# A change to a kernel

A Trainium2 kernel in raw Bass. Each change is traced through the code before it is run; then its result is given, and at the end why.

## The inputs

From the reference program:

~~~python
D_MODEL = 1024
BATCH = 1
SEQ = 256
DEPTH = 2
CHUNK = 64
EPS = 1e-6
ROPE_BASE = 10000.0
RET_HEADS = 4
RET_DIM = 128
RET_VDIM = 128
ATT_HEADS = 8
ATT_DIM = 64
ATT_LEFT_CHUNKS = 8
REL_CLIP = 128
REL_SIZE = CHUNK - 1 + REL_CLIP + 1
SB_HEADS = 16
SB_DIM = 64
SB_BLOCK = 128
N_EXPERTS = 16
N_GROUPS = 4
TOP_K = 2
D_EXPERT = 512
N_EVEN = (DEPTH + 1) // 2
N_ODD = DEPTH // 2
RET_W = RET_HEADS * RET_DIM
RET_VW = RET_HEADS * RET_VDIM
ATT_W = ATT_HEADS * ATT_DIM
EVEN_IN = 2 * RET_W + 2 * RET_VW + 3 * ATT_W
EVEN_MIX = RET_VW + ATT_W
EVEN_SPLITS = (RET_W, 2 * RET_W, 2 * RET_W + RET_VW, 2 * RET_W + 2 * RET_VW,
               2 * RET_W + 2 * RET_VW + ATT_W, 2 * RET_W + 2 * RET_VW + 2 * ATT_W)
SB_W = SB_HEADS * SB_DIM
ODD_IN = 3 * SB_W
HEAD_DIM = 64
N_A_LAYERS = DEPTH // 2
N_B_LAYERS = DEPTH - N_A_LAYERS
MEM_LEN = 256
MEM_HEADS = 4
MEM_W = MEM_HEADS * HEAD_DIM
RWKV_HEADS = (D_MODEL - MEM_W) // HEAD_DIM
RWKV_W = RWKV_HEADS * HEAD_DIM
BLOCK = 128
def setup_inputs(seed=0):
    out = dict(first_inputs(seed))
    for name, value in second_inputs(seed + 1).items():
        if name != "x":
            out[name + "_2"] = value
    return out
def setup_inputs(seed=0):
    import zlib
    import numpy as np
    out = dict(_drawn_inputs(seed))
    spreads = {}
    factors = {'att_q_norm_g': 8.0,
     'att_k_norm_g': 3.64,
     'ffn_pre_norm_2': 4.765,
     'mix_norm_2': 3.517,
     'ffn_post_norm_2': 5.769,
     'mem_norm_2': 8.0,
     'mem_q_norm_2': 8.0,
     'mem_k_norm_2': 8.0,
     'a_w_up_2': 5.368,
     'a_a0_2': 3.176,
     'a_kk_scale_2': 64.0,
     'a_k_a_2': 6.016,
     'a_lnx_g_2': 52.633,
     'a_lnx_b_2': 64.0,
     'b_q_norm_2': 8.0,
     'kv_norm_2': 22.355,
     'kv_k_norm_2': 21.697,
     'rel_bias_2': 17.36}
    for name, (base, spread) in spreads.items():
        noise = np.random.default_rng([zlib.crc32(name.encode()), seed]).standard_normal(out[name].shape)
        drawn = base * np.exp(spread * noise) if base else spread * noise
        out[name] = __import__('jax').numpy.asarray(drawn.astype(out[name].dtype))
    for name, factor in factors.items():
        out[name] = (out[name] * factor).astype(out[name].dtype)
    return out
~~~

## The kernel

This version passes the check below. Parts that the changes do not touch are left out, as marked.

~~~python
import math
from contextlib import ExitStack
import numpy as np
import concourse.bass as bass
from concourse import mybir
F32 = mybir.dt.float32
F32R = mybir.dt.float32r
I32 = mybir.dt.int32
ALU = mybir.AluOpType
ACT = mybir.ActivationFunctionType
AX = mybir.AxisListType
NRAW = 7
# ... lines 13 to 15 left out
RE, RF = 0.3, 0.3
# ... lines 17 to 28 left out
    def __init__(self, name):
        self.name = name
        self.us = 0.0
        self.columns = 0.0
        self.place = None
# ... lines 34 to 50 left out
    def activation(self, out, src, *args, **kw):
        return self.some(count(src))
    def tensor_reduce(self, out, src, *args, **kw):
        return self.some(count(src))
    def tensor_tensor(self, out, *args, **kw):
        return self.some(count(out))
    def tensor_scalar(self, out, *args, **kw):
        return self.some(count(out), 0.5)
# ... lines 59 to 62 left out
    def __init__(self, name):
        self.name = name
        self.under = ""
        self.counts = {"": 0}
        self.front = 0
        self.ops = []
        self.us = 0.0
        self.when = {}
        self.latest = 0.0
        self.ticks = {}
# ... lines 73 to 92 left out
    def do(self, fn, *after, back=False):
        u = self.under
        self.counts[u] = n = self.counts.get(u, 0) + 1
        if self.when is not None:
            self.when[self.name + u, n] = t = self.estimate(fn, after)
            if not back:
                self.latest = max(self.latest, t)
        if not back and not u:
            self.front = n
        self.ops.append(("op", (self.name + u, fn), flat(after)))
        return (self.name + u, n)
# ... lines 104 to 129 left out
def emit(e, name, ops, sems, known):
    for kind, what, toks in ops:
# ... lines 132 to 161 left out
def until(over):
    while not over():
        yield
# ... lines 165 to 182 left out
        return sum(len(l.ops) for l in K.lanes)
# ... lines 184 to 194 left out
        K.rot = streams[i][1]
# ... lines 196 to 210 left out
def bc(ap, axis, n):
    a = ap.unsqueeze(axis)
    shape = list(a.shape)
    shape[axis] = n
    return a.broadcast_to(shape)
COLS = {}
def _cols():
    at = 0
# ... lines 219 to 227 left out
    at = 0
# ... lines 229 to 235 left out
    def __init__(self, n, srcs, raw, hi, lo):
        self.n = n
        self.srcs = srcs
        self.K = srcs[0].shape[0] // 128
        self.N = srcs[0].shape[1]
        self.one = self.K * self.N
        self.size = self.one * len(srcs)
        self.raw_all, self.hi_all, self.lo_all = (r[:, 0:self.size] if r is not None else None for r in (raw, hi, lo))
        self.ready = []
        self.due = 0.0
# ... lines 246 to 248 left out
    def raw(self, k, a, b, part=0):
# ... lines 250 to 255 left out
    def __init__(self, n):
        super().__init__([[] for _ in range(n)])
        self.held = set()
        self.turn = list(range(n))
# ... lines 260 to 262 left out
    def claim(self, turn=None):
        turn = self.turn if turn is None else turn
        i = next(i for i in turn if i not in self.held)
        turn.remove(i)
        turn.append(i)
        self.held.add(i)
        return i
class Guess:
    def __init__(self, K):
        self.K = K
        self.seen = 0
        self.came, self.free = {-1: 0.0}, {}
        self.pieces = []
        self.size = {}
    def arrive(self, k):
        free = self.free.get(k - len(self.K.ring), 0.0)
# ... lines 279 to 290 left out
    def cut(self, early=False):
        K = self.K
# ... lines 293 to 301 left out
        K.act.us = max(K.act.us, self.came[k]) + 0.1 + n / 1200
        K.lows.us = max(K.lows.us, K.act.us + 0.14) + 0.1 + n / (960 if K.lows is K.dve else 450)
# ... lines 304 to 314 left out
class Core:
# ... lines 316 to 319 left out
        self.early = None
# ... lines 321 to 340 left out
        self.bfree = Places(8)
        self.rot = [4, 5, 6, 7]
        self.smfree = Places(4)
        self.tf = {"f": [], "h": [], "l": []}
    def ps(self, b):
        return self.m["ps"][:, 512 * b:512 * b + 512]
    def con(self, name):
        a, n = CONS[name]
        return self.m["con"][:, a:a + n]
    def col(self, name, i=0, n=1):
        a, _ = COLS[name]
        return self.m["col"][:, a + i:a + i + n]
    def ar(self, at, n):
        return self.m["ar"][:, at:at + n]
    def bank(self):
        return self.bfree.claim(self.rot)
    def fence(self):
        return [l.over() for l in (self.pe, self.act, self.dve, self.pool)]
    def ld(self, key, out, src, *after, lane=None):
        return (lane or self.sp).dma(key, self.counts, out, src, *after)
# ... lines 361 to 382 left out
    def cut_piece(self):
        c, i = self.pieces.pop(0)
        free = self.split_free[c.half]
        s = slice(i * c.size // 2, (i + 1) * c.size // 2)
        h = self.act.do(lambda e: e.activation(c.hi_all[:, s], c.raw_all[:, s], ACT.Copy), c.came, free, back=True)
        lo = self.lows.do(lambda e: e.tensor_tensor(c.lo_all[:, s], c.raw_all[:, s], c.hi_all[:, s], ALU.subtract), h, c.came, free, back=True)
# ... lines 389 to 392 left out
    def done(self, c, tok):
# ... lines 394 to 400 left out
        c.over = True
# ... lines 402 to 404 left out
        for i, (slot, tok) in enumerate(self.slots):
# ... lines 406 to 408 left out
    def borrow(self, slots):
        self.borrowed |= set(slots)
        self.ring = tuple(i for i in range(NRAW) if i not in self.borrowed)
        if self.dry:
            return []
        toks = [t for s, t in self.slots if s in slots]
        assert len(toks) == len(slots), (self.slots, slots)
        return toks
# ... lines 417 to 429 left out
        assert not self.pieces and all(c is None or c.over for c in self.last_of)
# ... lines 431 to 446 left out
    def pump(self):
        go = not self.dry
        while go:
# ... lines 450 to 452 left out
            if got:
                slot, free = got
                srcs, split, _ = self.plan[n]
                raw = self.slot_mem(slot)
# ... lines 457 to 462 left out
                else:
                    c = Chunk(n, srcs, raw, None, None)
                c.slot, c.over, c.since = slot, False, self.mms
                self.chunks[n] = c
                for j, src in enumerate(srcs):
                    c.came = self.ld(f"raw{slot}", c.raw_all[:, j * c.one:(j + 1) * c.one].rearrange("p (k n) -> p k n", n=c.N),
# ... lines 469 to 472 left out
            if n < self.issued and n <= self.taken + self.ahead:
# ... lines 474 to 476 left out
                    go = True
                elif not self.wide and (c.prev is None or c.prev.over):
                    self.pieces += [(c, 0), (c, 1)]
                    self.cut += 1
                    go = True
    ada = None
    def mm(self, seq, *after):
        def fn(e):
            for o, l, r, a, b in seq:
                i = e.matmul(o, l, r, start=a, stop=b)
            return i
        self.mms += 1
        if self.pieces and self.mms - self.pieces[0][0].since >= LAG:
            self.cut_piece()
        if self.dry:
            self.guess.cut(early=True)
        return self.pe.do(fn, *after)
    def tp(self, seq, *after):
        eye = self.con("eye")
        def fn(e):
            for o, i in seq:
                p = i.shape[0]
                x = e.transpose(o, i, eye[0:p, 0:p])
            return x
        return self.pe.do(fn, *after)
    def rsqrt(self, src, scale, eps, *after, slot=None):
        n = src.shape[-1]
        self.smslot = self.smfree.claim() if slot is None else slot
        at = 128 * self.smslot
        sm = self.m["sm"]
        v, y, a, b = (sm[:, at + i * 32:at + i * 32 + n] for i in range(4))
        d = self.dve
        free = self.smfree[at // 128]
        t = d.do(lambda e: e.tensor_scalar(v, src, scale, eps, ALU.mult, ALU.add), after, free)
        t = d.do(lambda e: e.tensor_scalar(y.bitcast(I32), v.bitcast(I32), -0.5, 1597463007.0, ALU.mult, ALU.add), t)
        for _ in range(3):
            t = d.do(lambda e: e.scalar_tensor_tensor(a, y, -0.5, y, ALU.mult, ALU.mult), t)
            t = d.do(lambda e: e.tensor_tensor(b, a, v, ALU.mult), t)
            t = d.do(lambda e: e.scalar_tensor_tensor(y, b, 1.5, y, ALU.add, ALU.mult), t)
        return y, t
    def rsqrt_pool(self, src, scale, low, *after, slot=None):
        n = src.shape[-1]
        self.smslot = self.smfree.claim() if slot is None else slot
        at = 128 * self.smslot
        sm = self.m["sm"]
        v, y, a = (sm[:, at + i * 32:at + i * 32 + n] for i in range(3))
        free = self.smfree[at // 128]
        t = self.dve.do(lambda e: e.tensor_scalar(v, src, scale, low[0], ALU.mult, low[1]), after, free)
        first = t
        p = self.pool
        t = p.do(lambda e: e.tensor_scalar(y.bitcast(I32), v.bitcast(I32), -0.5, 1597463007.0, ALU.mult, ALU.add), t)
        for _ in range(3):
# ... lines 529 to 532 left out
        return y, t, first
    def row_stats(self, x, xtok, junk, jfree, pool=False):
        slot = self.smfree.claim()
        ss = self.m["ss"][:, slot * 2:slot * 2 + 2]
        ts = None
        for b in range(2):
            ts = self.act.do(lambda e, b=b: e.activation(junk, x[:, b, :], ACT.Square, accum_out=ss[:, b:b + 1]),
                             xtok[b], jfree, self.smfree[slot], ts)
        if pool:
            return self.rsqrt_pool(ss, 1.0 / 1024, (1e-6, ALU.add), ts, slot=slot)[0:2]
        return self.rsqrt(ss, 1.0 / 1024, 1e-6, ts, slot=slot)
# ... lines 544 to 555 left out
    def make_ht(self, *args, **kw):
        return run_all(self.making_ht(*args, **kw))
    def making_ht(self, x, xtok, scale, shift=None, split=True, nk=8, tok=None, early=False):
        m = self.m
        hf, hh, hl = (m[n][:, :].rearrange("p (k n) -> p k n", k=8) for n in ("htf", "hth", "htl"))
# ... lines 561 to 569 left out
        turned = {}
        if early:
# ... lines 572 to 574 left out
            scale, shift, tok = scale()
        for kp in range(nk // 2):
            b, t = turned.get(kp) or turn(kp)
            p = self.ps(b)
            low = []
# ... lines 580 to 610 left out
def ffn(K, norm, w_in, w_out, early=None):
    m = K.m
    X = m["x"]
    F = w_in.shape[1] // 2
    S = F // 256
    fence = K.quiet = K.fence()
    K.rot = [4, 5, 6, 7]
    junk = K.ar(0, 1024)
    diag = K.ar(1024, 256)
    R = K.ar(1280, 256)
    G = [K.ar(1536 + 512 * i, 512) for i in range(2)]
    V = [K.ar(2560 + 512 * i, 512) for i in range(2)]
    AH = [m["ah"][:, 512 * i:512 * i + 512] for i in range(2)]
    AL = [m["al"][:, 512 * i:512 * i + 512] for i in range(2)]
    _, ht = K.make_ht(X, K.xtok, norm)
    st = {}
    def stats():
        r, t = K.row_stats(X, K.xtok, junk, fence)
        st["half"] = K.m["ss"][:, 8:10]
        ds = [K.dve.do(lambda e, b=b: e.tensor_scalar(diag[:, 128 * b:128 * b + 128], K.con("eye"), r[:, b:b + 1], None, ALU.mult),
                       t, fence, K.ready) for b in range(2)]
        th = K.dve.do(lambda e: e.tensor_scalar(st["half"], r, 0.5, None, ALU.mult), t, fence)
        K.smfree[K.smslot] = [th]
        st["th"] = th
        return ds
# ... lines 636 to 640 left out
        K.bfree[b] = [st["R"]]
# ... lines 642 to 653 left out
    gfree, vfree, afree = [[fence]] * 2, [[fence]] * 2, [[fence]] * 2
# ... lines 655 to 657 left out
    for s in range(S + 1):
# ... lines 659 to 662 left out
        if s < S:
            c = K.take(w_in[:, 256 * s:256 * s + 256], True)
            gb, tg = w_in_part(c, s)
# ... lines 666 to 703 left out
    for half in range(2):
        for tb in range(2):
            xs = X[:, tb, 512 * half:512 * half + 512]
            b = tb * 2 + half
            t = K.dve.do(lambda e, xs=xs, b=b, tb=tb: e.scalar_tensor_tensor(xs, K.ps(b), st["half"][:, tb:tb + 1], xs, ALU.mult, ALU.add),
                         last[tb, half], st["th"])
# ... lines 710 to 712 left out
    def __init__(self, K, bank):
        self.K, self.bank = K, bank
        self.todo = [(l, g, k) for l in range(2) for g in range(3) for k in range(8)]
        self.got = {}
        m = K.m
        ca = m["ca"]
        t = K.act.do(lambda e: e.activation(m["ss"][:, 8:16], K.col("c", 0, 8), ACT.Silu), K.ready)
        self.ca = K.dve.do(lambda e: e.tensor_copy(ca[:, :].rearrange("p (k r) -> p k r", r=32), bc(m["ss"][:, 8:16], 2, 32)), t)
        self.free = None
    def step(self, n=1):
        K = self.K
        m = K.m
        for _ in range(n):
# ... lines 726 to 737 left out
        K = self.K
# ... lines 739 to 744 left out
        at = 16 * (3 * l + g)
        src = p.rearrange("p (c j r) -> p j c r", c=4, j=4)[:, :, :, 0:1].rearrange("p j c r -> p j (c r)")
        t = K.dve.do(lambda e: e.tensor_tensor(m["mod"][:, at:at + 16].rearrange("p (j c) -> p j c", j=4), src,
                                               K.col("adb", at, 16).rearrange("p (j c) -> p j c", j=4), ALU.add), t, K.ready)
        K.bfree[self.bank] = [t]
# ... lines 750 to 753 left out
        at = 16 * (3 * l + i // 2) + 8 * (i % 2)
        return self.K.m["mod"][:, at:at + 8], self.got[l, i // 2]
    def affine(self, l, which):
        K = self.K
# ... lines 758 to 764 left out
        K = self.K
# ... lines 766 to 768 left out
        toks = []
# ... lines 770 to 772 left out
            q = K.act.do(lambda e, h=h, b=b: e.activation(K.m["gb"][:, 512 * h:512 * h + 512], K.ps(b), ACT.Copy), q, K.gbfree)
# ... lines 774 to 778 left out
    slot = K.smfree.claim()
# ... lines 780 to 785 left out
    K.smfree[slot] = got
    return got
def proj(*args):
    return run_all(projecting(*args))
# ... lines 790 to 808 left out
    def __init__(self, K, src, ht, hi=None, lo=None):
        self.K, self.src, self.ht = K, src, ht
        self.hi, self.lo = hi or K.hi, lo or K.lo
        self.parts = src.shape[0] // 256
        self.toks = {}
        self.begun = 0
    def part(self, c):
        K, ht = self.K, self.ht
        w = K.take(self.src[256 * c:256 * c + 256, :], True)
        yield w.due
        first, last = self.begun == 0, self.begun == self.parts - 1
        self.begun += 1
        for half in range(2):
# ... lines 822 to 833 left out
        for half in range(2):
            for tb in range(2):
                do(tb, half, self.K.ps(tb * 2 + half), self.toks[tb, half])
        self.K.tf = {n: [self.toks[1, 1]] for n in "fhl"}
# ... lines 838 to 852 left out
        K.xtok[tb][half] = [t]
        K.gbfree = [t]
    add_gated.last = [None, None]
    return apply
def head_norming(K, T, n, sq, dim, eps, tok, free):
    t = K.act.do(lambda e: e.activation(sq, T, ACT.Square), tok, free)
    yield
    slot = K.smfree.claim()
    s = K.m["hn"][:, 32 * slot:32 * slot + n]
    s_ = s if len(T.shape) == 3 else s.rearrange("p (b n) -> p b n", b=T.shape[1])
    t = K.dve.do(lambda e: e.tensor_reduce(s_, sq, AX.X, ALU.add), t, K.smfree[slot])
    r, t, _ = K.rsqrt_pool(s, 1.0 / dim, (eps, ALU.add), t, slot=slot)
    yield
    r = r if len(T.shape) == 3 else r.rearrange("p (b n) -> p b n", b=T.shape[1])
    t = K.dve.do(lambda e: e.tensor_tensor(T, T, bc(r, len(T.shape) - 1, dim), ALU.mult), t)
    K.smfree[slot] = [t]
    return t
def head_norm(K, T, n, sq, dim, eps, tok, free):
    t = K.act.do(lambda e: e.activation(sq, T, ACT.Square), tok, free)
    slot = K.smfree.claim()
    s = K.m["hn"][:, 32 * slot:32 * slot + n]
    t = K.dve.do(lambda e: e.tensor_reduce(s, sq, AX.X, ALU.add), t, K.smfree[slot])
    r, t = K.rsqrt(s, 1.0 / dim, eps, t, slot=slot)
    t = K.dve.do(lambda e: e.tensor_tensor(T, T, bc(r, 2, dim), ALU.mult), t)
    K.smfree[K.smslot] = [t]
    return t
def pair_t(K, T, pairs, dst, scale, tok, free):
    toks = []
    for p0 in range(0, pairs, 2):
        m = min(2, pairs - p0)
        b = K.bank()
        p = K.ps(b)
        t = K.tp([(p[:, 256 * j + 128 * tb:256 * j + 128 * tb + 128], T[:, tb, 128 * (p0 + j):128 * (p0 + j) + 128])
                  for j in range(m) for tb in range(2)], tok, K.bfree[b])
        d = dst[:, 256 * p0:256 * (p0 + m)]
        t = K.act.do(lambda e, d=d, p=p, m=m: e.activation(d, p[:, 0:256 * m], ACT.Copy, scale=scale), t, free)
        K.bfree[b] = [t]
        toks += [t] * m
    return toks
def pair_bd(K, T, pairs, dst, scale, tok, free):
    toks = []
# ... lines 894 to 905 left out
        K.bfree[b] = [t]
# ... lines 907 to 909 left out
    def __init__(self, K, q, kb, v, negbias, causal, P, T, stat, toks, free):
        self.K, self.q, self.kb, self.v, self.negbias, self.P, self.T, self.stat, self.toks = K, q, kb, v, negbias, P, T, stat, toks
        self.n0 = 128 if causal else 256
        self.blocks = [(0, 0), (1, 0), (1, 1)] if causal else [(0, 0), (1, 0), (0, 1), (1, 1)]
        self.free = free
        self.pfree, self.tfree = [free] * len(P), [free] * len(T)
        self.ex, self.sc, self.tt = {}, {}, {}
# ... lines 917 to 921 left out
        K, n0 = self.K, self.n0
# ... lines 923 to 929 left out
        for ib, x, o, col in self.parts(p)[2:] + self.parts(p)[:2]:
# ... lines 931 to 942 left out
        toks = []
        for d, ib, src, o, col in todo:
# ... lines 945 to 955 left out
        K = self.K
# ... lines 957 to 959 left out
        for j, (_, _, o, _) in enumerate(self.parts(p)):
            d = K.dve.do(lambda e, o=o, w=weights[:, j:j + 1]: e.tensor_scalar(o, o, w, None, ALU.mult), tok, self.ex[p])
        self.sc[p] = [d]
    def turned(self, p, j=None):
        K = self.K
        j = p % len(self.T) if j is None else j
        T = self.T[j]
        at = {(ib, x): o for ib, x, o, _ in self.parts(p)}
# ... lines 968 to 985 left out
        T = self.T[j]
        n = 128 * len(self.blocks)
        seq = []
        for jb in range(2):
# ... lines 990 to 998 left out
        K = self.K
        b = K.bank()
        t = self.products(p, K.ps(b)[:, 0:256], K.bfree[b])
        K.bfree[b] = [done(p, K.ps(b)[:, 0:256], t)]
# ... lines 1003 to 1017 left out
def to_halves(K, k0, free, ready):
    def done(p, ps, t):
        k = k0 + p
        h, l = K.hi(k, 0, 256), K.lo(k, 0, 256)
        a = K.act.do(lambda e: e.activation(h, ps, ACT.Copy), t, free)
        d = K.dve.do(lambda e: e.tensor_tensor(l, ps, h, ALU.subtract), a, t, free)
        ready[k] = [d]
        return d
    return done
def relative_bias(K):
    F, H = K.ar(4096, 384), K.ar(5120, 2048)
    tf = K.ld("evb", F[0:8, 127:319], K.t["relb"])
# ... lines 1030 to 1032 left out
    s2 = K.ld("scr", H.rearrange("p (h n) -> p h n", h=8),
              bass.AP(K.m["scr"].tensor, 0, [[1, 128], [384, 8], [1, 256]]), s1, lane=K.pool)
    return H, s2
def even(K, ada):
    m, t = K.m, K.t
    A = K.ar
    w = t["even_w_in"][0]
    fence = K.fence()
    D = K.dve.do
# ... lines 1042 to 1048 left out
    H, s2 = K.relative_bias
    K.rot = [0, 1, 2, 3]
# ... lines 1051 to 1053 left out
        K.ahead = 0
        K.narrow()
        return ada.affine(0, 0)
    _, ht = K.make_ht(xn, xt, affine, early=True)
    K.ahead = 1
    tx = K.pe.name, K.pe.counts[""]
    tc = K.ld("evc", A(9216, 2304), t["evc"], fence)
    bias = m["htf"]
    toks = {}
    free = {i: [fence] for i in range(7)}
    def group(i, func=ACT.Copy):
        b, tm = yield from projecting(K, w, 512 * i, 512, ht)
        for tb in range(2):
# ... lines 1067 to 1069 left out
    def turn_bias():
        toks = []
        for g in range(4):
            b = K.bank()
            q = K.mm([(K.ps(b), K.con("flip"), H[:, 512 * g:512 * g + 512], True, True)], s2, K.bfree[b], K.ready)
            q = D(lambda e, b=b, g=g: e.tensor_tensor(bias[:, 512 * g:512 * g + 512].rearrange("p (h n) -> p h n", h=2),
                                                      K.ps(b).rearrange("p (h n) -> p h n", h=2), bc(mask, 1, 2), ALU.add), q, ht, tc)
            K.bfree[b] = [q]
            toks.append(q)
            yield
        return toks
# ... lines 1081 to 1093 left out
        for _ in range(n):
            ada.step()
            yield
    W = [0, 1, 2, 3]
    run_all(group(0))
    _, r1 = weave(K, (group(1), W, 0), (rotary(RQ, toks[0], [tx]), W, 0))
    _, r2, _ = weave(K, (group(2), W, 0), (rotary(RK, toks[1], [tx, r1]), W, 0), (steps(3), W, HA))
    _, tb_, _ = weave(K, (group(3, ACT.Silu), W, 0), (turn_bias(), [4, 5], 0), (steps(3), W, HA))
    free[4] = free[5] = free[6] = tb_
    QK = A(7168, 2048)
    cat = A(0, 1024).rearrange("p (b n) -> p b n", b=2)
    sq = A(2048, 1024).rearrange("p (n d) -> p n d", d=128)
    st, sfree = {}, [fence, fence]
# ... lines 1107 to 1117 left out
        retention.turned = turned = q
# ... lines 1119 to 1144 left out
        tv = q
# ... lines 1146 to 1149 left out
        slot = K.smfree.claim()
# ... lines 1151 to 1153 left out
        r, a, _ = K.rsqrt_pool(s, 1.0 / 128, (1e-6, ALU.add), a, slot=slot)
# ... lines 1155 to 1160 left out
        K.smfree[slot] = [d]
        return d, tv
    gk = m["hg"][:, 0:1]
    tg = D(lambda e: e.scalar_tensor_tensor(gk, K.col("attq"), -0.125, K.col("attk"), ALU.mult, ALU.mult), K.ready)
    sq2 = A(6144, 1024).rearrange("p (n d) -> p n d", d=64)
    KB, QT = A(7168, 2048), A(1024, 1024)
    def others():
        yield from group(4)
        _, nq = yield from together(group(5), norm_of(4, [fence, tb_]))
# ... lines 1170 to 1176 left out
        _, (tq, nk, tz) = yield from together(group(6), ready())
# ... lines 1178 to 1180 left out
    (tq, tk), (ret, tv), _ = weave(K, (others(), W, HC), (retention(), [4, 5, 6], 0), (steps(6), W, HA))
    last_proj = K.pe.name, K.pe.counts[""]
    K.rot = [0, 1, 2, 3]
    K.tf = {"f": [], "h": [last_proj], "l": [last_proj]}
    _, ht = K.make_ht(cat, [[[ret]], [[ret]]], K.con("ones")[:, 0:8], nk=4)
    ht = dict(enumerate(ht))
    bufs = [A(9216, 768), A(9984, 768), A(4096, 768)]
    att = Attention(K, lambda p: QT[:, 256 * p:256 * p + 256], lambda p: KB[:, 512 * p:512 * p + 512],
# ... lines 1189 to 1219 left out
def odd(K, ada):
    m, t = K.m, K.t
    A = K.ar
    w = t["odd_w_in"][0]
    fence = K.fence()
    W, S = [0, 1, 2, 3], [4, 5, 6]
    QB, KT = A(0, 4096), A(4096, 2048)
    V = A(6144, 2048).rearrange("p (b n) -> p b n", b=2)
    xn = A(8192, 2048).rearrange("p (b n) -> p b n", b=2)
    hf = m["htf"]
# ... lines 1230 to 1238 left out
    _, ht = K.make_ht(xn, xt, sc, sh, tok=ta)
    tx = K.pe.name, K.pe.counts[""]
    tm = K.ld("oddm", mask, t["oddm"], fence, ht)
    tok, ready = {}, {}
    rfree = {n: [[tx, fence, ht]] * len(r) for n, r in rings.items()}
    st = [dict() for _ in range(8)]
    over = {}
# ... lines 1246 to 1249 left out
    def projections():
# ... lines 1251 to 1306 left out
    def logs(p):
# ... lines 1308 to 1325 left out
    def values(p):
# ... lines 1327 to 1329 left out
        for x in range(2):
            o, h = K.ps(b)[64 * x:64 * x + 64, 0:256], 64 * (2 * p + x)
            seq += [(o, V[:, 0, h:h + 64], a[:, 256 * x:256 * x + 256], True, False),
                    (o[:, 128:256], V[:, 1, h:h + 64], a[:, 512 + 128 * x:640 + 128 * x], False, True)]
        x = K.mm(seq, st[p]["a"], tok["v", p // 4], K.bfree[b])
        rfree["b"][ci] = [x]
        h, l, src = hi(p, 0, 256), lo(p, 0, 256), K.ps(b)[:, 0:256]
        free = fence if p < 4 else over["proj"]
        y = K.act.do(lambda e: e.activation(h, src, ACT.Copy), x, free)
        z = K.dve.do(lambda e: e.tensor_tensor(l, src, h, ALU.subtract), y, free)
        K.bfree[b] = [z]
        ready[p] = [z]
    def attention():
        yield from until(lambda: ("k", 0) in tok)
        K.act.ops.append(("table", "natural_log_exp_and_others", []))
        for i in range(8 + 3):
            if i < 8:
                yield from until(lambda: ("k", i) in tok)
                scores(i)
                yield
            if 0 <= i - 1 < 8:
                logs(i - 1)
# ... lines 1352 to 1355 left out
            if 0 <= i - 3 < 8:
                yield from until(lambda: ("v", (i - 3) // 4) in tok)
                values(i - 3)
                yield
    def adas():
        n, done = K.taken, 0
# ... lines 1362 to 1371 left out
def moe(K, ada, l):
    m, t = K.m, K.t
    A = K.ar
# ... lines 1375 to 1377 left out
    H = A(0, 2048)
# ... lines 1379 to 1383 left out
    XS = [m["htf"][:, :], get(2048)[0]]
# ... lines 1385 to 1392 left out
    R = [get(32)[0] for _ in range(10)]
# ... lines 1394 to 1398 left out
    s, sel, eq, o1, o2, s2, ch, cm, pm, u = R
    X = m["x"]
# ... lines 1401 to 1414 left out
    def route():
        slot = K.smfree.claim()
        junk = XS[1][:, 0:1024]
        hf = m["htf"][:, :].rearrange("p (k n) -> p k n", k=8)
# ... lines 1419 to 1456 left out
        th, thh, thl = {}, {}, {}
# ... lines 1458 to 1770 left out
class Room:
    def __init__(self, *aps):
        self.aps = [[a, 0, a.shape[-1]] for a in aps]
    def get(self, n):
        for r in self.aps:
            if r[1] + n <= r[2]:
                r[1] += n
                return r[0][:, r[1] - n:r[1]]
        raise AssertionError(f"no room for {n}: {[r[2] - r[1] for r in self.aps]}")
def mem_load(K, xm, fence):
    return K.ld("mem", xm.rearrange("p (b n) -> p b n", b=2), K.t["mem"].rearrange("o (b p) d -> p (o b) d", p=128), fence)
# ... lines 1782 to 1839 left out
    def __init__(self, K):
        self.K = K
        self.over = []
    def begin(self):
        K, t = self.K, self.K.t
        room = Room(K.ar(3584, 8704))
        self.work, self.MKB, self.MV, self.KR, self.MC, self.rest = (room.get(n) for n in (4096, 1024, 512, 2048, 896, 128))
        self.tm = mem_load(K, K.m["htf"], K.quiet)
        self.tc = K.ld("amc", self.MC, t["amc"], K.quiet)
        self.KR = [self.KR[:, 1024 * i:1024 * i + 1024].rearrange("p (b h n) -> p b h n", b=2, h=2) for i in range(2)]
        self.zero = [K.dve.do(lambda e, i=i, s=s, h=h: e.memset(self.KR[i][s, :, h, :], 0.0), K.quiet)
                     for i in range(2) for s, h in ((slice(64, 128), 0), (slice(0, 64), 1))]
        kk, sq, tmp = self.work[:, 2048:2560], self.work[:, 2560:3072], self.work[:, 3072:4096]
        self.kv = mem_kv(K, 0, K.m["htf"], self.tm, kk.rearrange("p (b n) -> p b n", b=2), sq, tmp, self.MKB, self.MV, K.quiet,
                         lambda: self.over.append(True))
    def stats(self):
        next(self.kv)
    def turned(self):
        for _ in range(5):
            next(self.kv)
def amix(K):
# ... lines 1861 to 2062 left out
    def matrices(p, rd):
# ... lines 2064 to 2239 left out
        for h in range(2):
            q1 = D(lambda e, h=h: e.tensor_tensor(v2(Q)[hs[h]], v2(K.ps(bq)[hs[h], 0:256]), KR[i][hs[h], :, h, 128:256], ALU.add), xy, rd["kr"], fr("q"))
# ... lines 2242 to 2275 left out
    def outputs(p, y, y2, q1, o, bv):
# ... lines 2277 to 2282 left out
        sm = m["hn"][:, at:at + 8]
# ... lines 2284 to 2347 left out
    def all_preparing():
        r, tr = K.row_stats(m["x"], K.xtok, junk, fence)
        rs = K.smslot
        yield from until(lambda: ht)
        tR.append(rstd_row(K, r, tr, diag, R, fence, rs))
        b, tm, q1 = yield from narrow()
# ... lines 2354 to 2358 left out
        tqm = A(lambda e, p=K.ps(b): e.activation(qm, p, ACT.Copy), x, fence)
# ... lines 2360 to 2388 left out
    yt, outs, rd, pr, mkv, hfree, begun = {}, {}, {}, {}, [], [], []
# ... lines 2390 to 2394 left out
def shared_kv(K):
# ... lines 2396 to 2398 left out
    KB, V = K.ar(7680, 3072), K.ar(10752, 1536).rearrange("p (b n) -> p b n", b=2)
    tz = K.pool.do(lambda e: e.memset(KB, 0.0), fence)
    kr = K.ar(0, 1536).rearrange("p (b n) -> p b n", b=2)
    sq = K.ar(1536, 1536)
    _, ht = K.make_ht(m["x"], K.xtok, K.col("kvn", 0, 8))
    r, tr = K.row_stats(m["x"], K.xtok, K.ar(3072, 1024), fence)
    slot = K.smslot
    for g in range(3):
        b, tm = proj(K, t["kv_w"], 512 * g, 512, ht)
        for tb in range(2):
            p = K.ps(b[tb])
            for dst, a, n in (((kr[:, tb, 0:512], 0, 512),), ((kr[:, tb, 512:768], 0, 256), (V[:, tb, 0:256], 256, 256)),
                              ((V[:, tb, 256:768], 0, 512),))[g]:
                x = K.act.do(lambda e, dst=dst, a=a, n=n, p=p, tb=tb: e.activation(dst, p[:, a:a + n], ACT.Copy, scale=r[:, tb:tb + 1]),
                             tm, tr, fence)
# ... lines 2414 to 2416 left out
    K.smfree[slot] = [x]
    gain = m["hg"][:, 2:3]
    tg = K.dve.do(lambda e: e.scalar_tensor_tensor(gain, K.col("bq"), -0.125, K.col("kvk"), ALU.mult, ALU.mult), K.ready)
    n = head_norm(K, K.ar(0, 1536).rearrange("p (n d) -> p n d", d=64), 24, sq.rearrange("p (n d) -> p n d", d=64), 64, 1e-6, tk, fence)
# ... lines 2421 to 2502 stand in the diff
        nm, l = s5[:, :, :, 0, :], s5[:, :, :, 1, :]
        def v(w):
            return w.rearrange("p (g j c) -> p g j c", g=3, j=2)
        x = A(lambda e: e.activation(v(w1), l, ACT.Ln), list(att.ex.values()), K.smfree)
        x = D(lambda e: e.tensor_tensor(v(w1), v(w1), nm, ALU.subtract), x)
        x = D(lambda e: e.tensor_tensor(w3, v(w1)[:, 0], v(w1)[:, 1], ALU.max), x, K.smfree)
        yield
        x = D(lambda e: e.tensor_tensor(w3, w3, v(w1)[:, 2], ALU.max), x)
        x = D(lambda e: e.tensor_tensor(v(w1), v(w1), bc(w3, 1, 3), ALU.subtract), x)
        x = A(lambda e: e.activation(w1, w1, ACT.Exp), x)
# ... lines 2513 to 2516 left out
        y = D(lambda e: e.tensor_tensor(v(w2), l, bc(w3, 1, 3), ALU.mult), y)
        y = D(lambda e: e.reciprocal(w2, w2), y)
        y = D(lambda e: e.tensor_tensor(w1, w1, w2, ALU.mult), y)
        yield
# ... lines 2521 to 2527 stand in the diff
                att.scaled(p, w1[:, 4 * p:4 * p + 4], y)
            if 0 <= i - 1 < 6:
                att.turned(order[i - 1], (i - 1) % 2)
                yield
            if 0 <= i - 2 < 6:
                p = order[i - 2]
                g, j = p // 2, p % 2
                if g == 0:
                    banks[j] = [1, 3][j]
                b = banks[j]
                q = att.products(p, K.ps(b)[:, 0:256], K.bfree[b] if g == 0 else None, first=g == 0, last=g == 2)
                if g == 2:
                    K.bfree[b] = [out(j, K.ps(b)[:, 0:256], q)]
                yield
# ... lines 2542 to 2552 stand in the diff
    run_all(out.part(0))
    out.apply(add_plain(K))
def start(K, first):
    t, m = K.t, K.m
    a = K.ld("par", m["con"][:, :], t["con"])
    a = K.ld("par", m["col"][:, :], t["col"])
    K.ready = a
    a = K.ld("par", m["rw"][:, 0:128].rearrange("p (k n) -> p k n", n=16), t["router_w"].rearrange("(k p) n -> p k n", p=128))
    a = K.ld("par", m["rw"][:, 128:144], t["router_b"].unsqueeze(0).broadcast_to([128, 16]))
    K.ready = a
    xt = K.ld("x", m["x"], t["x"].rearrange("o (b p) d -> p (o b) d", p=128))
    K.xtok = [[[xt], [xt]], [[xt], [xt]]]
    K.gbfree = None
    if first == "even":
# ... lines 2567 to 2569 left out
def finish(K):
    toks = [K.ld("out", K.t["out"].rearrange("o (b p) d -> p (o b) d", p=128), K.m["x"], K.xtok)]
    K.sp.ops.append(("wait", None, toks))
    K.sp.ops.append(("wait", None, flat(K.fence())))
def sections(K, which):
    t = K.t
    L = t.__getitem__
    start(K, which[0])
    for s in which:
        if s in ("even", "odd", "moe0", "moe1") and not K.ada:
            K.ada = Ada(K, 7)
        if s == "even":
            even(K, K.ada)
        if s == "odd":
            odd(K, K.ada)
        if s == "kv":
            shared_kv(K)
        if s == "bmix":
            bmix(K)
# ... lines 2589 to 2591 left out
            moe(K, K.ada, int(s[3]))
        if s in ("pre0", "pre1", "post0", "post1"):
            n, l = s[:-1], int(s[-1])
# ... lines 2595 to 2600 stand in the diff
def program(nc, t, which=ALL):
    stack = ExitStack()
    with stack:
# ... lines 2604 to 2606 left out
        mem = {
            "hi": sb("hi", NSPLIT * 2048, F32R), "lo": sb("lo", NSPLIT * 2048, F32R),
            "ah": sb("ah", 1024, F32R), "al": sb("al", 1024, F32R), "raw": sb("raw", NRAW * 2048),
            "htf": sb("htf", 2048), "hth": sb("hth", 2048, F32R), "htl": sb("htl", 2048, F32R),
            "con": sb("con", NCON), "col": sb("col", NCOL), "sm": sb("sm", 512), "ss": sb("ss", 16),
            "gb": sb("gb", 1024), "ca": sb("ca", 256), "ms": sb("ms", 256), "rw": sb("rw", 144),
            "mod": sb("mod", 96), "aff": sb("aff", 32), "hn": sb("hn", 128), "hg": sb("hg", 8), "st": sb("st", 64), "ka1": sb("ka1", 18),
        }
        ar = -(-nc.sbuf_base // 32) * 32
# ... lines 2616 to 2620 left out
        mem["scr"] = nc.dram_tensor("scratch", [32, 384], F32).ap()
        mem["x"] = sb("xs", 2048)[:, :].rearrange("p (b d) -> p b d", b=2)
        mem["ps"] = stack.enter_context(nc.psum_tensor("b_ps", [128, 4096], F32))
# ... lines 2624 to 2628 left out
        keys = [l.name + u for l in lanes for u in l.counts] + sorted(K.counts)
        sems = {k: stack.enter_context(nc.semaphore(f"s_{k}")) for k in keys}
        with nc.Block() as block:
            @block.sync
            def _(e):
                emit(e, "sp", K.sp.ops, sems, {})
            @block.tensor
            def _(e):
                emit(e, "pe", K.pe.ops, sems, {})
            @block.scalar
            def _(e):
                emit(e, "act", K.act.ops, sems, {})
            @block.vector
            def _(e):
                emit(e, "dve", K.dve.ops, sems, {})
            @block.gpsimd
            def _(e):
                emit(e, "pool", K.pool.ops, sems, {})
# ... lines 2647 to 2667 left out
def constants():
    i = np.arange(128)
    con = np.zeros((128, NCON), np.float32)
# ... lines 2671 to 2686 left out
    s2 = np.concatenate([-s, s], 1).reshape(2, 128, 128).transpose(1, 0, 2).reshape(128, 256)
# ... lines 2688 to 2704 left out
    bmc = np.concatenate([np.where((d >= 0) & (d <= 128) if g == 0 else (d >= 0) & (d % (4, 16)[g - 1] == 0), 0.0, BIG)
# ... lines 2706 to 2709 left out
    onehot = (np.arange(32)[:, None] == bucket[None, :]).astype(np.float32)
    return {"con": con, "evc": evc, "oddm": om, "amc": amc, "bmc": bmc, "onehot": onehot}
def kernel(**inputs):
# ... lines 2713 to 2716 left out
    for name, a in layout(inputs).items():
        a = np.ascontiguousarray(a)
        arrays[f"in_{name}_dram"] = a
        args[name] = nc.dram_tensor(f"in_{name}_dram", a.shape, mybir.dt.from_np(a.dtype), kind="ExternalInput").ap()
    args["out"] = nc.dram_tensor("out_0_dram", (1, 256, 1024), F32, kind="ExternalOutput").ap()
# ... lines 2722 to 2724 left out
~~~

## The check

Each version is built for the chip and then run in the instruction-level simulator with its race detector on. The run must end, and the outputs must be finite and agree with the reference within bounds. A version can fail by a data race, a semaphore race, a deadlock, NaN or inf, wrong values, a read of memory that it has not written, or a refusal by the build. The simulator fills memory that was never written with NaN and refuses most reads of bytes that still belong to an earlier tile. The race detector takes semaphore waits and drains, with what follows from them, as order. Queue order serves between TensorE's matmuls and transposes, except in the row-tile case below; on another engine it does not order a compute instruction's write after an earlier compute instruction's read, whatever the distance. It also counts as data races, when nothing orders them, two engines on one PSUM bank and 32-partition quadrant, reads included; two matmuls from different row tiles of one tiling mode into one bank and quadrant; and two Pool instructions in which different Q7 cores both read or both write the same 16 partitions, the cores being counted from each operand's start partition. A wait on an engine's compute instruction covers its earlier compute instructions. Most reads of SBUF or PSUM bytes last written under another tensor's name are refused, padding included.

## Change 1, to the kernel above

~~~diff
--- before.py
+++ after.py
@@ -2421,82 +2421,107 @@
     tt = pair_bd(K, kr, 6, KB, gain, [n, tg], tz)
     K.tf = {n_: [tm] for n_ in "fhl"}
     K.kv = (KB, V, tt, x)
+class BeforeBmix:
+    def __init__(self, K):
+        self.K = K
+        self.over = []
+    def begin(self):
+        K, t, m = self.K, self.K.t, self.K.m
+        fence = [K.quiet, K.borrow((5, 6))]
+        slot = m["raw"][:, 5 * 2048:7 * 2048]
+        self.slot, hf = slot, m["htf"]
+        self.MKB, self.MV, xm = slot[:, 0:1024], slot[:, 1024:1536], slot[:, 2048:4096]
+        tm = mem_load(K, xm, fence)
+        OH, F, tab = K.ar(3584, 384), K.ar(3968, 384), K.ar(4352, 12)
+        self.H = [K.ar(4608, 1536), K.ar(6144, 1536)]
+        c = K.ld("bmc", OH[0:32, :], t["onehot"], fence)
+        c = K.ld("bmc", tab[0:32, :], t["rel_bias"], fence)
+        self.masks = m["gb"][:, 0:768]
+        self.tmk = K.ld("bmm", self.masks, t["bmc"], fence)
+        b = K.bank()
+        x = K.mm([(K.ps(b)[0:12, 0:384], tab[0:32, :], OH[0:32, :], True, True)], c, K.bfree[b])
+        x = K.act.do(lambda e, p=K.ps(b): e.activation(F[0:12, :], p[0:12, 0:384], ACT.Copy), x, fence)
+        K.bfree[b] = [x]
+        self.tf = K.ld("scr2", m["scr"][16:28, :], F[0:12, :], x, lane=K.pool)
+        self.th = [K.ld("scr2", self.H[half].rearrange("p (h n) -> p h n", h=6),
+                        bass.AP(m["scr"].tensor, 384 * (16 + 6 * half), [[1, 128], [384, 6], [1, 256]]), self.tf, fence, lane=K.pool)
+                   for half in range(2)]
+        self.kv = mem_kv(K, 1, xm, tm, hf[:, 0:512].rearrange("p (b n) -> p b n", b=2), hf[:, 512:1024], hf[:, 1024:2048], self.MKB, self.MV,
+                         fence, lambda: self.over.append(True))
+    def stats(self):
+        next(self.kv)
+    def turned(self):
+        for _ in range(5):
+            next(self.kv)
 def bmix(K):
     m, t = K.m, K.t
     A, D, G = K.act.do, K.dve.do, K.mm
-    fence = [K.fence(), K.borrow((5, 6))]
-    K.rot = [0, 1, 2, 3, 4, 5, 6, 7]
+    if not K.early:
+        K.quiet = K.fence()
+        K.early = BeforeBmix(K)
+        K.early.begin()
+        K.early.stats()
+        K.early.turned()
+    E = K.early
+    fence = K.fence()
     KB, V, tkb, tv = K.kv
     bias, QT, small = K.ar(0, 3072), K.ar(3072, 1536), K.ar(4608, 1536)
     qr = K.ar(6144, 1536).rearrange("p (b n) -> p b n", b=2)
-    slot = m["raw"][:, 5 * 2048:7 * 2048]
-    MKB, MV, xm = slot[:, 0:1024], slot[:, 1024:1536], slot[:, 2048:4096]
+    slot, MKB, MV = E.slot, E.MKB, E.MV
     qm = slot[:, 1536:2048].rearrange("p (b n) -> p b n", b=2)
-    H, masks = m["afree"][:, 0:1536], m["gb"][:, 0:768]
-    OH, F, tab = K.ar(3072, 384), K.ar(3456, 384), K.ar(3840, 12)
-    c = K.ld("bmc", OH[0:32, :], t["onehot"], fence)
-    c = K.ld("bmc", tab[0:32, :], t["rel_bias"], fence)
-    tmk = K.ld("bmm", masks, t["bmc"], fence)
-    b = K.bank()
-    x = G([(K.ps(b)[0:12, 0:384], tab[0:32, :], OH[0:32, :], True, True)], c, K.bfree[b])
-    x = A(lambda e, p=K.ps(b): e.activation(F[0:12, :], p[0:12, 0:384], ACT.Copy), x, fence)
-    K.bfree[b] = [x]
-    tf = K.ld("scr2", m["scr"][16:28, :], F[0:12, :], x, lane=K.pool)
+    hf = m["htf"]
+    tb_, tq, tqm, ht, done = [], {}, [], {}, []
+    stat = m["st"][:, 0:48]
     def turn_bias():
-        toks = []
-        for half in range(2):
-            s2 = K.ld("scr2", H.rearrange("p (h n) -> p h n", h=6),
-                      bass.AP(m["scr"].tensor, 384 * (16 + 6 * half), [[1, 128], [384, 6], [1, 256]]), tf, fence, toks, lane=K.pool)
-            for _ in range(4):
-                yield
-            for g in range(3):
-                b = K.bank()
-                q = G([(K.ps(b), K.con("flip"), H[:, 512 * g:512 * g + 512], True, True)], s2, K.bfree[b])
-                h0 = 6 * half + 2 * g
-                mk = masks[:, 256 * (h0 // 4):256 * (h0 // 4) + 256]
-                q = D(lambda e, h0=h0, mk=mk, p=K.ps(b): e.tensor_tensor(bias[:, 256 * h0:256 * h0 + 512].rearrange("p (h n) -> p h n", h=2),
-                                                                        p.rearrange("p (h n) -> p h n", h=2), bc(mk, 1, 2), ALU.add),
-                      q, tf, tmk, fence)
-                K.bfree[b] = [q]
-                toks.append(q)
-                yield
-        return toks
-    hf = m["htf"]
-    junk = hf[:, 1024:2048]
-    W, S = [0, 1, 2, 3], [4, 5, 6, 7]
-    tm = mem_load(K, xm, fence)
-    (tmb, tmv), tb_ = weave(K, (mem_kv(K, 1, xm, tm, hf[:, 0:512].rearrange("p (b n) -> p b n", b=2), hf[:, 512:1024], junk, MKB, MV, fence, lambda: None), W, 0),
-                            (turn_bias(), S, RE))
-    over = K.fence()
-    K.rot = S
-    _, ht = K.make_ht(m["x"], K.xtok, K.col("mix", 8, 8))
-    r, tr = K.row_stats(m["x"], K.xtok, junk, over)
-    rs = K.smslot
-    K.rot = W
-    for g in range(2):
-        b, tm = proj(K, t["b_w_q"][0], 512 * g, 512, ht)
-        for tb in range(2):
-            p = K.ps(b[tb])
-            for dst, a, n in (((qr[:, tb, 0:512], 0, 512),), ((qr[:, tb, 512:768], 0, 256), (qm[:, tb, :], 256, 256)))[g]:
-                x = A(lambda e, dst=dst, a=a, n=n, p=p, tb=tb: e.activation(dst, p[:, a:a + n], ACT.Copy, scale=r[:, tb:tb + 1]), tm, tr, over)
-            K.bfree[b[tb]] = [x]
-    K.smfree[rs] = [x]
-    last_proj = tm
-    ht = {}
-    n = head_norm(K, K.ar(6144, 1536).rearrange("p (n d) -> p n d", d=64), 24, hf[:, 0:1536].rearrange("p (n d) -> p n d", d=64), 64, 1e-6, x, over)
-    K.rot = [0, 1, 2, 3, 4, 5, 6, 7]
-    tq = pair_t(K, qr, 6, QT, 1.0, [n], over)
-    T = [slot[:, 2048:2816], slot[:, 2816:3584]]
-    stat = m["st"][:, 0:48]
-    att = Attention(K, lambda p: QT[:, 256 * p:256 * p + 256], lambda p: KB[:, 512 * p:512 * p + 512],
-                    lambda h, jb: V[:, jb, 64 * h:64 * h + 64], lambda h: bias[:, 256 * h:256 * h + 256], True,
-                    [(bias[:, 512 * p:512 * p + 512], small[:, 256 * p:256 * p + 256]) for p in range(6)], T, stat,
-                    lambda p: [tq[p], tkb[p], tv], [tb_, over])
+        for g in range(6):
+            b = K.bank()
+            q = G([(K.ps(b), K.con("flip"), E.H[g // 3][:, 512 * (g % 3):512 * (g % 3) + 512], True, True)], E.th[g // 3], K.bfree[b])
+            mk = E.masks[:, 256 * (g // 2):256 * (g // 2) + 256]
+            q = D(lambda e, g=g, mk=mk, p=K.ps(b): e.tensor_tensor(bias[:, 512 * g:512 * g + 512].rearrange("p (h n) -> p h n", h=2),
+                                                                  p.rearrange("p (h n) -> p h n", h=2), bc(mk, 1, 2), ALU.add),
+                  q, E.tmk, fence)
+            K.bfree[b] = [q]
+            tb_.append(q)
+            yield
+    def queries():
+        yield from until(lambda: E.over)
+        over = K.fence()
+        _, hx = yield from K.making_ht(m["x"], K.xtok, K.col("mix", 8, 8))
+        r, tr = K.row_stats(m["x"], K.xtok, hf[:, 0:1024], over)
+        rs = K.smslot
+        for g in range(2):
+            b, tm = yield from projecting(K, t["b_w_q"][0], 512 * g, 512, hx)
+            yield from until(lambda: len(tb_) == 6)
+            for tb in range(2):
+                p = K.ps(b[tb])
+                for dst, a, n in (((qr[:, tb, 0:512], 0, 512),), ((qr[:, tb, 512:768], 0, 256), (qm[:, tb, :], 256, 256)))[g]:
+                    x = A(lambda e, dst=dst, a=a, n=n, p=p, tb=tb: e.activation(dst, p[:, a:a + n], ACT.Copy, scale=r[:, tb:tb + 1]),
+                          tm, tr, over, tb_)
+                K.bfree[b[tb]] = [x]
+            if g:
+                K.smfree[rs] = [x]
+                tqm.append(x)
+                done.append(tm)
+            yield
+            c, n = (slice(0, 512), 8) if g == 0 else (slice(512, 768), 4)
+            sq = hf[:, 0:128 * n].rearrange("p (b n d) -> p b n d", b=2, d=64)
+            x = yield from head_norming(K, qr[:, :, c].rearrange("p b (n d) -> p b n d", d=64), 2 * n, sq, 64, 1e-6, x, over)
+            yield
+            for i, x in enumerate(pair_t(K, qr[:, :, c], n // 2, QT[:, 1024 * g:1024 * g + 128 * n], 1.0, [x], over)):
+                tq[4 * g + i] = x
+            yield
     def dilated():
+        yield from until(lambda: 0 in tq and len(tb_) == 6)
+        att = Attention(K, lambda p: QT[:, 256 * p:256 * p + 256], lambda p: KB[:, 512 * p:512 * p + 512],
+                        lambda h, jb: V[:, jb, 64 * h:64 * h + 64], lambda h: bias[:, 256 * h:256 * h + 256], True,
+                        [(bias[:, 512 * p:512 * p + 512], small[:, 256 * p:256 * p + 256]) for p in range(6)],
+                        [slot[:, 2048:2816], slot[:, 2816:3584]], stat, lambda p: [tq[p], tkb[p], tv], [tb_, fence])
         for p in range(6):
+            yield from until(lambda: p in tq)
             att.scores(p)
             yield
             yield
+        yield from until(lambda: done)
         w1, w2 = m["sm"][:, 0:24], m["sm"][:, 32:56]
         w3 = m["sm"][:, 64:72].rearrange("p (j c) -> p j c", j=2)
         s5 = stat.rearrange("p (g j s c) -> p g j s c", g=3, j=2, s=2)
@@ -2521,7 +2546,7 @@
         for i in range(4):
             K.smfree[i] = [y]
         order = [0, 2, 4, 1, 3, 5]
-        out, banks = to_halves(K, 0, last_proj, ht), {}
+        out, banks = to_halves(K, 0, done, ht), {}
         for i in range(len(order) + 2):
             if i < 6:
                 p = order[i]
@@ -2542,11 +2567,17 @@
         for i in range(4):
             K.smfree[i] = [att.sc[5]]
     def memory():
-        room = Room(hf[:, :], m["gb"][:, :])
-        hfree = [over, n, tb_]
-        yield from mem_att(K, slot[:, 1536:2048].rearrange("p (n d) -> p n d", d=64), x, MKB, MV, [tmb, tmv], room, hfree, to_halves(K, 2, last_proj, ht))
-    weave(K, (dilated(), [0, 2, 4, 5], 0), (memory(), [6, 7], RF))
+        yield from turn_bias()
+        yield from until(lambda: tqm)
+        room = Room(slot[:, 3584:4096], m["gb"][:, :], m["afree"][:, :])
+        yield from mem_att(K, slot[:, 1536:2048].rearrange("p (n d) -> p n d", d=64), tqm[0], MKB, MV, mkv[0], room, [fence, tb_],
+                           to_halves(K, 2, done, ht))
+    mkv = []
+    def keys():
+        mkv.append((yield from E.kv))
+    weave(K, (dilated(), [2, 4, 5], 0), (memory(), [6, 7], RF), (keys(), [3, 7], RE), (queries(), [0, 1], 0))
     K.give_back([K.fence()])
+    K.early = None
     K.gbfree = [K.fence()]
     out = Product(K, t["b_w_out"][0], ht)
     run_all(out.part(1))
@@ -2595,6 +2626,8 @@
             i = which.index(s) + 1
             if which[i:i + 1] == ("amix",):
                 K.early = BeforeAmix(K)
+            if which[i:i + 1] == ("bmix",):
+                K.early = BeforeBmix(K)
             ffn(K, K.col(n, 8 * l, 8), L(f"ffn_{n}_w_in")[l], L(f"ffn_{n}_w_out")[l], K.early)
     finish(K)
 ALL = ("even", "moe0", "odd", "moe1", "pre0", "amix", "post0", "kv", "pre1", "bmix", "post1")
~~~

### Trace

1. Hunks in order.
 - New class `BeforeBmix`: raw slots 5 and 6 borrowed; `xm`, `MKB`, `MV` placed in them; `OH`, `F`, `tab` at ar 3584, 3968, 4352; two `H` buffers at ar 4608 and 6144; masks in `gb`; one bank; keys `bmc`, `bmm`, `scr2`; `mem_kv` on `htf`.
 - `bmix` head: the setup block goes, `E` is read, `K.rot` is no longer set there.
 - `turn_bias`: one loop of six, tokens in `tb_`, both `H` buffers.
 - `queries`: generator; junk and squares in `hf[:, 0:1024]`, banks [0, 1].
 - `dilated`: Attention is built inside; banks [2, 4, 5]; `done` replaces `last_proj`.
 - `memory`: room is slot columns 3584:4096, `gb` and `afree`; banks [6, 7]; `keys` on [3, 7].
 - `sections`: `K.early = BeforeBmix(K)` before the ffn that precedes bmix.

2. Space in `ar` during ffn pre1. The ffn ends with `V` at 2560 + 1024 = 3584. `OH` is 3584..3968, `F` 3968..4352, `tab` 4352..4364, `H[0]` 4608..6144, `H[1]` 6144..7680, and `KB` begins at 7680 with `V` at 10752. Nothing overlaps.

3. Reuse of those columns in bmix. `QT` is 3072..4608, over `OH`, `F` and `tab`. The pool DMA reads `F`; its token `tf` precedes `th`, the flip matmuls and `tb_`, and the query copies wait for `tb_` before the norm and `pair_t`. `small` (4608) has free `[tb_, fence]`. `qr` (6144) lies on `H[1]`; `yield from until(lambda: len(tb_) == 6)` and the `tb_` operand of the copy close it. `bias` (0..3072) waits for the new `fence`, which covers the ffn.

4. Indices of `turn_bias`. Trip g=0: `H[0]` columns 0..512, mask 0, bias 0. Trip g=3: `H[1]` columns 0..512, mask 256, bias 1536. Trip g=5: `H[1]` 1024..1536, mask 512, bias 2560. The old h0 = 6·half + 2g gives the same triples, so the values match.

5. The loads of `H`. The lines are `self.tf = K.ld("scr2", m["scr"][16:28, :], F[0:12, :], x, lane=K.pool)` and then, for half 0 and 1, `K.ld("scr2", self.H[half]..., self.tf, fence, lane=K.pool)`. By the name handed to `ld`, all three count on `s_scr2`. With 16 per DMA the store brings it to 16; the halves are due at 32 and 48.
 Question: can both halves be in flight at once? Each waits only for `self.tf` and `fence`. Half 1 has no operand derived from half 0. In the removed code the load had `tf, fence, toks`, and `toks` held the DVE adds of the first half, so half 1 could not start until half 0 had landed and been read. That order has gone with the block.
 Question: does anybody wait between the two? `turn_bias` does: g=0..2 use `E.th[0]`, g=3..5 use `E.th[1]`. So PE waits for 32 at g=0, before any wait for 48.
 After the store there are two sets of 16 increments with nothing between them. The Trainium skill's DMA page says that each participating engine posts its own +1, that DMAs on one queue are not ordered in completion, and that two DMAs in flight on one semaphore let the earlier threshold be met by the later one's increments. For example, ten engines of half 0 and six of half 1 give 16 + 10 + 6 = 32 with part of `H[0]` missing. The wait for 32 can thus be met by different increments.

6. Can something else close step 5? The pool lane issues both DMAs, but issue order is not completion. `fence = K.fence()` in bmix takes `over()` of pe, act, dve and pool; nothing printed makes that a wait on `scr2`, and PE's first need of `scr2` is g=0. The long ffn in between makes an early pass unlikely in time, yet adds no order. The body of `dma` is left out, so a hidden wait on the previous DMA of a key cannot be excluded. The printed code offers no sign of one: `relative_bias` passes `s1` explicitly to the second `scr` load, and groups such as `par` and `bmc` use only a last token.

7. The `bmc` pair is also two DMAs on one key, but only the second token `c` is used, value 32 for both. No intermediate wait exists, so it is sound. `bmm` is a separate key.

8. `xm` against the new users of its columns. `T` is slot 2048:3584 and the room takes 3584:4096, freed by the bmix `fence`. Row statistics and turning of `xm` belong to `stats` and five more `next` calls, made before that fence as the method names suggest. `mem_kv` itself is left out, so the exact stops are not shown.

9. `hf[:, 0:1024]` as junk and square. `mem_kv` has `kk` at 0:512 and its square at 512:1024. `queries` starts after `E.over` and takes its own fence then. Whether the callback follows the last use of `kk` stands in the omitted lines; this remains open.
 Between its own trips: the DVE reduce of g=0 reads 0:1024 and the ACT square of g=1 writes 0:512. The `pair_t` transposes of g=0 wait for the normalised `qr`, and ACT waits for those before its later square. That chain orders the pair.

10. Shapes of `head_norming`. For g=0, T is [128, 2, 8, 64], n=16, and `sq` is 1024 columns as (2, 8, 64). For g=1 there are 4 heads, n=8, 512 columns. `s_` becomes (2, n/2) and `bc(r, 3, 64)` matches T. `tq` fills 0..3 then 4, 5; `QT` ends at 1024 + 512 = 1536.

11. Banks. `turn_bias` claims and releases before each yield. Banks 6 and 7 with `keys` on 3 and 7 leave 6 for it. `dilated` takes bank 1 for j=0 without a claim, but only after all six `tq` entries exist, when `queries` has made its last bank use; `K.bfree[b]` is passed at g=0. Bank 3 depends on `keys` having ended, as does `mkv[0]`; the weave rule is partly left out, so neither is settled, though both come late.

12. Weighing. The fault that the printed lines support is step 5: two `scr2` loads free to overlap, and a PE wait at the intermediate value. It exists on every schedule as a missing order and is met at the first flip matmul of bmix. The open points in steps 8, 9 and 11 rest on unseen lines and rank below. The forecast is a report of a semaphore race on `scr2`, the main doubt being the unseen `dma`.

Verdict before the run: it fails with a semaphore race (chance of passing: 17 in 100).

### Result

The version failed with a semaphore race.

~~~text
SemaphoreRace: PE (I-16803) waits for semaphore $147 s_scr2 >= 32, which can be met by Pool (I-29921) (incremented it to 16), Pool (I-29926) (incremented it to 32) and also by Pool (I-29921) (incremented it to 16), Pool (I-29927) (incremented it to 48): on hardware the wait may pass after either.
~~~

## Trying a fix

Step 5 found this fault. PE's wait for `s_scr2` at 32 is the wait on `E.th[0]`; I-29921 is the store to 16, and I-29926 and I-29927 are the two loads of `H`. The second load needs the first one's token, which also restores the removed order on one semaphore.

~~~diff
--- before.py
+++ after.py
@@ -2444,7 +2444,9 @@
         K.bfree[b] = [x]
         self.tf = K.ld("scr2", m["scr"][16:28, :], F[0:12, :], x, lane=K.pool)
-        self.th = [K.ld("scr2", self.H[half].rearrange("p (h n) -> p h n", h=6),
-                        bass.AP(m["scr"].tensor, 384 * (16 + 6 * half), [[1, 128], [384, 6], [1, 256]]), self.tf, fence, lane=K.pool)
-                   for half in range(2)]
+        self.th = []
+        for half in range(2):
+            self.th.append(K.ld("scr2", self.H[half].rearrange("p (h n) -> p h n", h=6),
+                                bass.AP(m["scr"].tensor, 384 * (16 + 6 * half), [[1, 128], [384, 6], [1, 256]]),
+                                self.tf, fence, self.th[-1:], lane=K.pool))
         self.kv = mem_kv(K, 1, xm, tm, hf[:, 0:512].rearrange("p (b n) -> p b n", b=2), hf[:, 512:1024], hf[:, 1024:2048], self.MKB, self.MV,
                          fence, lambda: self.over.append(True))
~~~

The second load is issued only after `s_scr2` has reached 32, so its increments come after all those that PE's wait counts. The load still waits for nothing that depends on itself, so no deadlock follows, and no buffer or semaphore is added. The remaining risk is a second fault behind the first, in the reuse of `htf`, the banks or the slot columns of steps 8, 9 and 11. A pass is more likely than not. Chance of passing: 77 in 100.

The patched version failed with a data race.

~~~text
RaceCondition: Single-core race (core 0)
WRITE(b_htf) without proper synchronization with prior op READ(b_htf) which is DVE instruction #1570, but this WRITE is only synchronized with DVE instructions through #1569.
Prior Instruction I-28635 : DVE TensorReduce out=[dt.float32@b_hn_set+32:[[128, 128], [1, 8]]] in=[dt.float32@b_htf_set+512:[[2048, 128], [64, 8], [1, 64]]] op=AluOpType.add axis=AxisListType.X  update:S[s_dve]++1
Current Instruction I-23332 : ACT Activation wait:S[s_dve]>=1537 out=[dt.float32@b_htf_set:[[2048, 128], [1, 1024]], dt.float32@b_ss_set+4:[[16, 128], [1, 1]]] in=[dt.float32@b_xs_set:[[2048, 128], [1, 1024]], 0, 1, 0] func=ActivationFunctionType.Square  update:S[s_act]++1
~~~

### A second try, on top of the first

The first fault is gone, and one that it hid now shows. DVE #1570 (I-28635) reduces `htf` columns 512 to 1023 as eight groups of 64: the key square that `BeforeBmix` gives `mem_kv`. I-23332 is ACT's `Square` with `junk` at `hf[:, 0:1024]` in `queries`. It waits for `s_dve` at 1537, and its order reaches only 1569. `over` is taken once `E.over` is set, before `making_ht` yields, while `keys` can still add norm work on `kk` and its square. In `BeforeAmix` those two lie in `work`, outside `htf`, so the callback likely marks only the end of the memory projection. The change put the junk on live columns. A repair needs a fence taken after `mem_kv` has ended, which `mkv` shows. The later squares in `hf[:, 0:128 * n]` use the same `over` and are mended with it.

~~~diff
--- before.py
+++ after.py
@@ -2488,6 +2488,7 @@
     def queries():
         yield from until(lambda: E.over)
+        _, hx = yield from K.making_ht(m["x"], K.xtok, K.col("mix", 8, 8))
+        yield from until(lambda: mkv)
         over = K.fence()
-        _, hx = yield from K.making_ht(m["x"], K.xtok, K.col("mix", 8, 8))
         r, tr = K.row_stats(m["x"], K.xtok, hf[:, 0:1024], over)
         rs = K.smslot
~~~

`keys` appends to `mkv` only after the last instruction of `mem_kv` is emitted, so the new fence covers #1570 and every other use of `kk`, its square and `tmp`. It also settles `mkv[0]` in `memory` and bank 3 in `dilated`, which both come after `queries`. No circular wait is seen, since `keys` takes nothing from `queries` after `E.over`. The unseen rule of `weave` and a further hidden race remain as risks. Chance of passing: 80 in 100.

The patched version passed the check.

The run confirms that both faults are cured together. The first hunk was also run alone and then met the second fault; the second was run only on top of the first, and the patched version was not run on a chip. Given up are the overlap of the two `H` loads, which one semaphore per load would have kept, and that of the query statistics and projection with the end of `mem_kv`. "Restores the removed order" is too strong: the removed `toks` also held the DVE adds. The callback's meaning was inferred, since the lines of `mem_kv` are left out; the patch's new fence does not rest on it, because `mkv` is filled only when `mem_kv` has ended. "A repair needs a fence" is too strong as well: columns for the junk and the squares that `mem_kv` does not use would also serve.

## Why change 1 failed

The rule comes from the Trainium skill's DMA page: two DMAs in flight on one semaphore let a wait pass before the earlier one has landed. The `toks` operand had protected the loads by holding the second until the first was consumed. A chip is exposed to reading part of `H[0]` too early; the long ffn makes that unlikely but orders nothing.

The second fault has the rule that a fence covers only what is already emitted when it is taken. A generator that goes on afterwards adds reads and writes that the fence does not know. The removed code took `over` only after the `weave` that held `mem_kv` had ended, so its later junk and squares in `htf` were ordered. With `keys` and `queries` in one `weave`, that no longer held. On a chip, too, nothing orders ACT's junk after those DVE reads, and the junk also covers the columns of `kk`.

The trace in hindsight. Step 5 decided the first fault: the three counts and the PE wait at 32 recur in the message, which fits the lost `toks` operand. Step 6 left open a wait hidden in the omitted `dma`; the result settles that none ordered these two loads.

Step 9 stood before the second fault. It named the columns of `kk` and its square, the early fence of `queries` and the open question of the callback, but step 12 ranked it below. The second run answers it: the callback does not follow the last use of the square. The doubt deserved more weight, since `keys` runs `E.kv` to its end in the same `weave` and the fence is taken before `making_ht` yields.

The pass of the patched version shows no fault left in steps 8 and 11 on the schedule that was built; their left-out lines remain unread.

To carry over. When loads are moved earlier and lose an operand that made one wait for the use of the other, check whether they still share a semaphore on which some engine waits for the intermediate count. When work that ran in sequence becomes generators woven together, check that a fence which is to order the reuse of shared memory is taken after the other generator has emitted its last use of it, or that another wait orders that reuse.
